# A change to a kernel

A Trainium2 kernel in raw Bass for eight cores. Each change is traced through the code before it is run; then its result is given, and at the end why.

## The inputs

From the reference program:

~~~python
D_MODEL = 1024
BATCH = 8
SEQ = 2048
DEPTH = 2
HEAD_DIM = 64
SWA_Q_HEADS = 8
SWA_KV_HEADS = 2
SWA_WINDOW = 128
MOBA_HEADS = 8
MOBA_BLOCK = 256
MOBA_TOPK = 3
MOBA_Q_CHUNK = 32
D_FF = 4 * D_MODEL
ROPE_THETA = 10000.0
NORM_EPS = 1e-6
NEG_INF = -1e30
SWA_Q_W = SWA_Q_HEADS * HEAD_DIM
SWA_KV_W = SWA_KV_HEADS * HEAD_DIM
MOBA_W = MOBA_HEADS * HEAD_DIM
IN_SPLITS = [SWA_Q_W, SWA_KV_W, SWA_KV_W, MOBA_W, MOBA_W, MOBA_W, D_MODEL, D_MODEL]
IN_W = int(sum(IN_SPLITS))
IN_OFFSETS = [int(o) for o in np.cumsum(IN_SPLITS)[:-1]]
_gather_bh = jax.vmap(jax.vmap(_take_blocks))
def setup_inputs(seed: int = 0) -> dict:
    key = jax.random.key(seed)
    ks = jax.random.split(key, 20)
    f32 = jnp.float32
    def nrm(k, shape, scale):
        return jax.random.normal(k, shape, f32) * scale
    x = jax.random.normal(ks[0], (BATCH, SEQ, D_MODEL), f32)
    c = jax.random.normal(ks[1], (BATCH, D_MODEL), f32)
    offs = jax.random.randint(ks[2], (BATCH, 1), 0, 1024, dtype=jnp.int32)
    positions = (jnp.arange(SEQ, dtype=jnp.int32)[None, :] + offs).astype(jnp.int32)
    return {
        "x": x,
        "c": c,
        "positions": positions,
        "rms_mix": 1.0 + nrm(ks[3], (DEPTH, D_MODEL), 0.05),
        "rms_mlp": 1.0 + nrm(ks[4], (DEPTH, D_MODEL), 0.05),
        "w_ada": nrm(ks[5], (DEPTH, D_MODEL, 6 * D_MODEL), 0.5 * D_MODEL ** -0.5),
        "b_ada": nrm(ks[6], (DEPTH, 6 * D_MODEL), 0.02),
        "w_in": nrm(ks[7], (DEPTH, D_MODEL, IN_W), D_MODEL ** -0.5),
        "q_norm_swa": 1.0 + nrm(ks[8], (DEPTH, HEAD_DIM), 0.05),
        "k_norm_swa": 1.0 + nrm(ks[9], (DEPTH, HEAD_DIM), 0.05),
        "q_norm_moba": 1.0 + nrm(ks[10], (DEPTH, HEAD_DIM), 0.05),
        "k_norm_moba": 1.0 + nrm(ks[11], (DEPTH, HEAD_DIM), 0.05),
        "swa_sinks": nrm(ks[12], (DEPTH, SWA_Q_HEADS), 0.5),
        "w_o_swa": nrm(ks[13], (DEPTH, SWA_Q_W, D_MODEL), SWA_Q_W ** -0.5),
        "w_o_moba": nrm(ks[14], (DEPTH, MOBA_W, D_MODEL), MOBA_W ** -0.5),
        "w_out": nrm(ks[15], (DEPTH, D_MODEL, D_MODEL), D_MODEL ** -0.5),
        "w_up": nrm(ks[16], (DEPTH, D_MODEL, D_FF), D_MODEL ** -0.5),
        "w_down": nrm(ks[17], (DEPTH, D_FF, D_MODEL), D_FF ** -0.5),
    }
~~~

## The kernel

This version passes the check below. Parts that the changes do not touch are left out, as marked.

~~~python
import numpy as np
from contextlib import ExitStack
import concourse.bass as bass
import concourse.mybir as mybir
from concourse.bass_utils import run_bass_kernel_spmd
F32 = mybir.dt.float32
BF16 = mybir.dt.bfloat16
I32 = mybir.dt.int32
AF = mybir.ActivationFunctionType
ALU = mybir.AluOpType
AX = mybir.AxisListType
D = 1024
SEQ = 2048
NT = 16
NS = 4
DFF = 4096
INW = 4352
EPS = 1e-6
NEG = -1.0e5
SCALE = 0.125
DSIZE = {F32: 4, BF16: 2, I32: 4}
TAB_SLACK = 4.0
ENGS = ['pe', 'act', 'dve', 'pool', 'sp']
class Sched:
    def __init__(self):
        self.ops = []
        self.last_writer = {}
        self.readers = {}
        self.last_dma = {}
        self.vt = 0.0
    def add(self, alts, reads=(), writes=(), dma_key=None, nbytes=0, tab=None):
        idx = len(self.ops)
# ... lines 33 to 59 left out
        self.ops.append(dict(alts=alts, eng=alts[0][0], fn=alts[0][1], dur=alts[0][2], deps=deps,
                             dma_key=dma_key, nbytes=nbytes, signal=False, vt=self.vt, tab=tab, tiles=tiles))
        return idx
    def window(self, first, t0, t1, last=None):
        ops = self.ops[first:last]
        total = sum(o['dur'] for o in ops) or 1.0
        acc = 0.0
        for o in ops:
            o['vt'] = t0 + (t1 - t0) * acc / total
            acc += o['dur']
    def schedule(self):
        ops = self.ops
# ... lines 72 to 88 left out
        def place(tile):
            if tile.line is not None and tile.line[tile.line[0]] is not tile:
                return None, 1e9
            if tile.more and sum(bank_free[b] < 1e8 for p in tile.allow for b in p) < 2:
                return None, 1e9
            best = None
            for p in tile.allow:
                f = max(bank_free[b] for b in p)
                if best is None or f < best[1]:
                    best = (p, f)
            return best
        def avail(i):
            r = ready_t[i]
            for tl in ops[i]['tiles']:
                if tl.banks is None:
                    r = max(r, place(tl)[1])
            return r
        self.switches = 0
        SEM = 0.08
        def landing(q, t, us):
            o = 'pool' if q == 'sp' else 'sp'
            dt = max(0.0, t - clock_b[0])
            a, b = sorted((q, o), key=lambda k: left_b[k])
            both = min(2 * left_b[a], dt)
            left_b[a] -= both / 2
            left_b[b] = max(0.0, left_b[b] - both / 2 - (dt - both))
            clock_b[0] = max(clock_b[0], t)
            left_b[q] += us
            return clock_b[0] + left_b[q] + min(left_b[o], left_b[q])
        def release(i):
            op = ops[i]
            if len(op['alts']) > 1:
                best = None
                for a in op['alts']:
                    c = max(ready_t[i], free[a[0]] + backlog[a[0]]) + a[2]
                    if best is None or c < best[0]:
                        best = (c, a)
                op['eng'], op['fn'], op['dur'] = best[1]
            backlog[op['eng']] += op['dur']
            pend[op['eng']].append((op['vt'], i))
# ... lines 129 to 203 left out
        self.ops = new
        self.last_writer = {k: pos[w] for k, w in self.last_writer.items()}
    def emit(self, nc, stack, final_wait_keys=()):
        ops = self.ops
# ... lines 208 to 214 left out
        def needs_edge(op, d):
            p = ops[d]
            return p['dma_key'] is not None or p['eng'] != op['eng'] or p['eng'] != 'pe'
# ... lines 218 to 230 left out
        sems = {e: stack.enter_context(nc.semaphore('s_' + e)) for e in ENGS if cnt[e] > 0}
        dsems = {k: stack.enter_context(nc.semaphore('d_%s' % k)) for k in dcnt}
# ... lines 233 to 236 left out
        for i, op in enumerate(ops):
# ... lines 238 to 250 left out
            for k, (v, d) in sorted(need.items(), key=lambda x: -x[1][1]):
                if kn.get(k, 0) >= v:
                    continue
                waits.append((k, v))
                for kk, vv in ops[d]['clock'].items():
                    if vv > kn.get(kk, 0):
# ... lines 257 to 261 left out
        block = stack.enter_context(nc.Block())
        def run(engname, eng):
            for i in per_eng[engname]:
                op = ops[i]
                for (kind, name), v in op['waits']:
                    eng.wait_ge(dsems[name] if kind == 'd' else sems[name], v)
                if op['fn'] is None:
                    continue
                ins = op['fn'](eng)
                if op['dma_key'] is not None:
                    ins.then_inc(dsems[op['dma_key']], 16)
                elif op['signal']:
                    ins.then_inc(sems[engname], 1)
        @block.tensor
        def _(e):
            run('pe', e)
        @block.scalar
        def _(e):
            run('act', e)
        @block.vector
        def _(e):
            run('dve', e)
        @block.gpsimd
        def _(e):
            run('pool', e)
        @block.sync
        def _(e):
            run('sp', e)
class Tile:
    gran = 2048
    def __init__(self, arena, allow, more, line):
        self.t = arena.t
        self.allow = allow
        self.more = more
        self.line = line
        if line is not None:
            line.append(self)
        self.banks = None
        self.left = 0
        self.end = 0.0
        self.name = self
    @property
    def base(self):
        return 0 if self.banks is None else self.banks[0] * 2048
    def view(self, shape, dt=F32, bank=0):
        return View(self, bank * 2048, tuple(shape), dt)
class Arena:
    base = 0
    def __init__(self, name, tensor, gran):
        self.name = name
        self.gran = gran
        self.t = {}
        for dt in (F32, BF16, I32):
            self.t[dt] = tensor if dt == tensor.dtype else tensor.bitcast(dt)
    def view(self, off, shape, dt):
        return View(self, off, tuple(shape), dt)
class View:
    def __init__(self, arena, off, shape, dt, p0=0, p1=128, idx=None, bc=None):
        self.arena, self.off, self.shape, self.dt = arena, off, shape, dt
        self.p0, self.p1 = p0, p1
        self.idx = idx if idx is not None else tuple(slice(0, n) for n in shape)
        self.bc = bc
    def __getitem__(self, key):
# ... lines 325 to 327 left out
        p0, p1 = self.p0, self.p1
        if isinstance(pk, slice) and pk != slice(None):
            p0, p1 = self.p0 + (pk.start or 0), self.p0 + pk.stop
        rest = list(key[1:])
        new = []
        ri = 0
        for cur in self.idx:
            if isinstance(cur, int):
                new.append(cur)
                continue
            if ri < len(rest):
                r = rest[ri]
                ri += 1
                if isinstance(r, int):
                    new.append(cur.start + r)
                else:
                    a = cur.start + (r.start or 0)
                    b = cur.start + (r.stop if r.stop is not None else cur.stop - cur.start)
                    new.append(slice(a, b))
            else:
                new.append(cur)
        return View(self.arena, self.off, self.shape, self.dt, p0, p1, tuple(new))
    def part(self, p0, p1):
        return View(self.arena, self.off, self.shape, self.dt, self.p0 + p0, self.p0 + p1, self.idx)
    @property
    def ap(self):
        esz = DSIZE[self.dt]
        n = int(np.prod(self.shape))
        e0 = (self.arena.base + self.off) // esz
        base = self.arena.t[self.dt][self.p0:self.p1, e0:e0 + n]
        if len(self.shape) > 1:
            names = ' '.join('d%d' % i for i in range(len(self.shape)))
            kw = {'d%d' % i: self.shape[i] for i in range(1, len(self.shape))}
            base = base.rearrange('p (%s) -> p %s' % (names, names), **kw)
        return base[(slice(None),) + tuple(self.idx)]
    @property
    def keys(self):
        esz = DSIZE[self.dt]
        strides = []
        s = esz
        for nn in reversed(self.shape):
            strides.append(s)
            s *= nn
        strides = strides[::-1]
        lo = self.off
        hi = self.off
        for i, cur in enumerate(self.idx):
            if isinstance(cur, int):
                lo += cur * strides[i]
                hi += cur * strides[i]
            else:
                lo += cur.start * strides[i]
                hi += (cur.stop - 1) * strides[i]
        hi += esz
        g = self.arena.gran
        halves = []
        if self.p0 < 64:
            halves.append(0)
        if self.p1 > 64:
            halves.append(1)
        return [(self.arena.name, gi, h) for gi in range(lo // g, (hi - 1) // g + 1) for h in halves]
class Raw:
    def __init__(self, ap, keys=()):
        self.ap = ap
        self.keys = list(keys)
TABS = {AF.Ln: 'ln', AF.Tanh: 'tanh', AF.Silu: 'silu', AF.Sin: 'sin'}
def _bc(v, where, n):
    a = v.ap
    dims = [list(x) for x in a.ap]
    dims.insert(where, [0, n])
    return Raw(bass.AP(a.tensor, a.offset, dims), v.keys)
def _host_consts():
    cb = np.zeros((128, 768), np.float32)
    cb[:, 0:128] = np.eye(128, dtype=np.float32)
    for m in range(128):
        if m % 64 < 32:
            cb[m + 32, 128 + m] = -1.0
        else:
            cb[m - 32, 128 + m] = 1.0
    cb[0:64, 256:320] = 1.0 / 64
    cb[64:128, 320:384] = 1.0 / 64
    cb[:, 384:512] = 1.0 / 1024
# ... lines 410 to 418 left out
    return cb, cf
XS0 = 0
RW = 65536
KV = 131072
TR = 172032
SB_BYTES = 212736
def build_program(L=2):
    nc = bass.Bass("TRN2", target_bir_lowering=False)
    x_d = nc.dram_tensor("x", [SEQ, D], F32, kind="ExternalInput").ap()
    out_d = nc.dram_tensor("out", [SEQ, D], F32, kind="ExternalOutput").ap()
    pos_d = nc.dram_tensor("pos", [SEQ], I32, kind="ExternalInput").ap()
    cT_d = nc.dram_tensor("cT", [128, 8], F32, kind="ExternalInput").ap()
    vec_d = nc.dram_tensor("vecs", [128, L * 68], F32, kind="ExternalInput").ap()
    sink_d = nc.dram_tensor("sinks", [L, 8], F32, kind="ExternalInput").ap()
    cb_d = nc.dram_tensor("cb", [128, 768], F32, kind="ExternalInput").ap()
    cf_d = nc.dram_tensor("cf", [128, 136], F32, kind="ExternalInput").ap()
    w_ada_d = nc.dram_tensor("w_ada", [L, D, 6 * D], F32, kind="ExternalInput").ap()
    w_in_d = nc.dram_tensor("w_in", [L, D, INW], F32, kind="ExternalInput").ap()
    w_oa_d = nc.dram_tensor("w_o_swa", [L, 512, D], F32, kind="ExternalInput").ap()
    w_ob_d = nc.dram_tensor("w_o_moba", [L, 512, D], F32, kind="ExternalInput").ap()
    w_out_d = nc.dram_tensor("w_out", [L, D, D], F32, kind="ExternalInput").ap()
    w_up_d = nc.dram_tensor("w_up", [L, D, DFF], F32, kind="ExternalInput").ap()
    w_dn_d = nc.dram_tensor("w_down", [L, DFF, D], F32, kind="ExternalInput").ap()
    xsp_d = [[nc.dram_tensor("xsp%d_%d" % (l, s), [128, 8, 512], F32, kind="Internal").ap() for s in range(NS)]
             for l in range(L)]
    cs_d = [nc.dram_tensor("cs%d" % s, [128, 1024], F32, kind="Internal").ap() for s in range(NS)]
    S = Sched()
    with ExitStack() as st:
        sbt = st.enter_context(nc.sbuf_tensor("SB", [128, SB_BYTES // 2], BF16))
        SBA = Arena('SB', sbt, 256)
        SBV = Arena('SBV', sbt, 8)
        PSA = Arena('PS', st.enter_context(nc.psum_tensor("PS", [128, 4096], F32)), 2048)
        def sb(off, shape, dt):
            return (SBV if TR <= off < TR + 6144 else SBA).view(off, shape, dt)
        lines = {}
        def tile(allow=None, more=False, line=None):
            return Tile(PSA, allow or pool_banks[0], more, lines.setdefault(line, [1]) if line else None)
        def ps(shape, dt=F32, allow=None, more=False, line=None):
            return tile(allow, more, line).view(shape, dt)
        def xslot(s):
            return sb(XS0 + s * 16384, (8, 512), F32)
        def ATs(s):
            return sb(XS0 + s * 16384, (8, 512), BF16)
        def hTs(s):
            return sb(XS0 + s * 16384 + 8192, (8, 512), BF16)
        identb = sb(TR, (128,), BF16)
        Rt = sb(TR + 256, (128,), BF16)
# ... lines 466 to 472 left out
        VB = TR + 2304
        def vec(l, off, n):
            return sb(VB + l * 1024 + off, (n,), F32)
        silc = sb(VB + 2048, (8,), BF16)
# ... lines 477 to 483 left out
        T0 = TR + 6144
# ... lines 485 to 503 left out
        csb = [sb(RW + 57344 + i * 4096, (2, 512), F32) for i in range(2)]
# ... lines 505 to 508 left out
        def nxt(name, lst):
            i = rot.get(name, 0)
            rot[name] = i + 1
            return lst[i % len(lst)]
        def fsize(v):
            a = v.ap
            n = 1
            for x in a.ap[1:] if hasattr(a, 'ap') else a.shape[1:]:
                n *= x[1] if hasattr(x, '__len__') else x
            return n
        def mms(items, after=()):
            r, w = list(after), []
            dur = 0.0
# ... lines 522 to 530 left out
            def fn(e, parts=parts):
                ins = None
                for o, l_, rr, a, b in parts:
                    ins = e.matmul(o.ap, l_.ap, rr.ap, start=a, stop=b)
                return ins
            S.add([('pe', fn, dur)], r, w)
        def mm(out, lhsT, rhs, start, stop):
            mms([(out, lhsT, rhs, start, stop)])
        def tr(out, in_, ident):
            S.add([('pe', lambda e, o=out, i=in_, d=ident: e.transpose(o.ap, i.ap, d.ap),
                    0.235 if in_.dt == F32 else 0.1)], list(in_.keys) + list(ident.keys), out.keys)
        def cost(eng, n, two=False, fast=1):
            if eng == 'act':
                return 0.175 + n * 0.000833
            if eng == 'dve':
                return 0.155 + n / 960.0 / fast
            return 0.25 + n * (0.0022 if two else 0.00155)
        def act(out, in_, func, bias=None, scale=1.0):
            r = list(in_.keys)
            kw = {'scale': scale}
            d = cost('act', fsize(in_))
            if bias is not None:
                r += list(bias.keys)
                kw['bias'] = bias.ap
                d += 0.09
            S.add([('act', lambda e, o=out, i=in_: e.activation(out=o.ap, in_=i.ap, func=func, **kw), d)],
                  r, out.keys, tab=TABS.get(func))
        def tt(out, in0, in1, op, engs=('dve',), fast=1):
            def fn(e, o=out, a=in0, b=in1):
                return e.tensor_tensor(out=o.ap, in0=a.ap, in1=b.ap, op=op)
            n = fsize(out)
            S.add([(g, fn, cost(g, n, True, fast)) for g in engs], list(in0.keys) + list(in1.keys), out.keys)
        def ts(out, in0, s1, s2, op0, op1=None, engs=('dve',), fast=1):
            r = list(in0.keys)
            a1, a2 = s1, s2
            if isinstance(s1, (View, Raw)):
                r += list(s1.keys)
                a1 = s1.ap
            if isinstance(s2, (View, Raw)):
                r += list(s2.keys)
                a2 = s2.ap
            def fn(e, o=out, a=in0):
                if op1 is None:
                    return e.tensor_scalar(out=o.ap, in0=a.ap, scalar1=a1, scalar2=None, op0=op0)
                return e.tensor_scalar(out=o.ap, in0=a.ap, scalar1=a1, scalar2=a2, op0=op0, op1=op1)
            S.add([(g, fn, cost(g, fsize(out), False, fast)) for g in engs], r, out.keys)
        def stt(out, in0, sc, in1, op0, op1):
            r = list(in0.keys) + list(in1.keys)
            a = sc
            if isinstance(sc, (View, Raw)):
                r += list(sc.keys)
                a = sc.ap
            S.add([('dve', lambda e, o=out, x=in0, y=in1: e.scalar_tensor_tensor(
                out=o.ap, in0=x.ap, scalar=a, in1=y.ap, op0=op0, op1=op1), cost('dve', fsize(out)) + 0.05)], r, out.keys)
        def cp(out, in_, engs=('dve',), fast=1):
            alts = []
            n = fsize(out)
            for g in engs:
                if g == 'act':
                    alts.append((g, lambda e, o=out, i=in_: e.copy(out=o.ap, in_=i.ap), cost(g, n)))
                else:
                    alts.append((g, lambda e, o=out, i=in_: e.tensor_copy(out=o.ap, in_=i.ap), cost(g, n, False, fast)))
            S.add(alts, in_.keys, out.keys)
        def reduce(out, in_):
            S.add([('dve', lambda e, o=out, i=in_: e.tensor_reduce(out=o.ap, in_=i.ap, axis=AX.X, op=ALU.add),
                    cost('dve', fsize(in_)))], in_.keys, out.keys)
        def memset(out, val, eng='dve'):
            S.add([(eng, lambda e, o=out.ap: e.memset(o, val), cost(eng, fsize(out)))], (), out.keys)
        dmac = {'sp': 0, 'pool': 0}
        def dma(out, in_, eng='sp', key=None, after=()):
            n = 128 * 4 * fsize(out if isinstance(out, View) else in_)
            if key is None:
                dmac[eng] += 1
                key = '%s%d' % (eng, dmac[eng] % 28)
            S.add([(eng, lambda e, o=out.ap, i=in_.ap: e.dma_start(out=o, in_=i), 0.45 if eng == 'sp' else 1.0)],
                  list(in_.keys) + list(after), out.keys, dma_key=key, nbytes=n)
        def wdma(dst, src2d):
            dma(dst, Raw(src2d.rearrange("(kc p) c -> p kc c", p=128)), 'pool')
        ALL = [(b,) for b in range(8)]
        pool_banks = [ALL]
        def at(t):
            S.vt = t
        at(-100.0)
        dma(sb(TR + 1536, (136,), F32), Raw(cf_d), 'sp')
        dma(cin, Raw(cT_d), 'sp')
        for l in range(L):
            dma(vec(l, 0, 68), Raw(vec_d[:, l * 68:(l + 1) * 68]), 'sp')
        dma(esink, Raw(sink_d.rearrange("l h -> (l h)").partition_broadcast(128)), 'sp')
        dma(sb(TR, (768,), BF16), Raw(cb_d), 'pool')
        act(silc, cin, AF.Silu)
        act(esink, esink, AF.Exp)
        for g in range(2):
            cp(esk[g * 64:(g + 1) * 64], SBV.view(esink.off, (L, 2, 4), F32)[g * 64:(g + 1) * 64, :, g])
        memset(kmpad, 0.0)
        def modv(l):
            return vec(l, 272, 48)
        def A1(l):
            return vec(l, 464, 8)
        def A2(l):
            return vec(l, 496, 8)
        def GAIN(l, i):
            return vec(l, 64 + i, 1) if False else sb(VB + l * 1024 + (64 + i) * 4, (1,), F32)
        def ada_group(l, g, wA):
            c0 = g * 2
            dma(wA, Raw(w_ada_d[l, :, c0 * 128:(c0 + 2) * 128].rearrange("(kc p) c -> p kc c", p=128)), 'pool')
            pm = ps((2,), more=True, line='ada')
            for j in range(2):
                for k in range(8):
                    mm(pm[:, j:j + 1], wA[:, k, j * 128:(j + 1) * 128], silc[:, k:k + 1], k == 0, k == 7)
            tt(modv(l)[:, c0:c0 + 2], pm, vec(l, 16, 48) if False else sb(VB + l * 1024 + (16 + c0) * 4, (2,), F32),
               ALU.add)
        def ada_fin(l, part):
            mv = modv(l)
            if part == 0:
                stt(A1(l), mv[:, 8:16], 1.0, sb(VB + l * 1024, (8,), F32), ALU.add, ALU.mult)
            else:
                stt(A2(l), mv[:, 32:40], 1.0, sb(VB + l * 1024 + 32, (8,), F32), ALU.add, ALU.mult)
                ts(mv[:, 16:24], mv[:, 16:24], 0.5, None, ALU.mult)
        def load_w1(l, t):
            at(t)
            w = dict(kb=sb(RW, (8, 512), BF16), vb=sb(RW + 8192, (8, 512), BF16),
                     qa=sb(RW + 16384, (8, 512), BF16), qb=sb(RW + 24576, (8, 512), BF16), kva=wkva)
            wdma(w['kva'], w_in_d[l, :, 512:768])
            wdma(w['kb'], w_in_d[l, :, 1280:1792])
            wdma(w['vb'], w_in_d[l, :, 1792:2304])
            nat = sb(KV + 32768, (8, 512), BF16)
            wdma(nat, w_in_d[l, :, 0:512])
            n5 = sb(KV + 32768, (8, 2, 4, 64), BF16)
            q5 = sb(RW + 16384, (8, 4, 2, 64), BF16)
            for g in range(2):
                cp(q5[:, :, :, g], n5[:, :, g], engs=('dve', 'pool'), fast=4)
            wdma(w['qb'], w_in_d[l, :, 768:1280])
            return w
        adab = [sb(T0 + 18176 + i * 4096, (8, 256), BF16) for i in range(3)]
        xin = [sb(KV + i * 4096, (8, 128), F32) for i in range(8)]
        def load_x(t, after=()):
            xi = xin[t % 8]
            dma(xi, Raw(x_d[t * 128:(t + 1) * 128, :].rearrange("p (a b) -> p a b", b=128)), 'sp', after=after)
            s, tq = t // 4, t % 4
            xs = xslot(s)
            for hb in range(2):
                pv = ps((4, 128))
                for kk in range(4):
                    tr(pv[:, kk], xi[:, hb * 4 + kk], identf)
                cp(xs[:, hb * 4:hb * 4 + 4, tq * 128:(tq + 1) * 128], pv, engs=('act', 'dve'))
        def rope_table(s):
            P0 = KV + 32768
            posi, x = sb(P0, (512,), I32), sb(P0 + 2048, (512,), F32)
            C, Ci = sb(P0 + 4096, (512,), F32), sb(P0 + 6144, (512,), I32)
            cs = csb[s] if s < 2 else sb(XS0 + 3 * 16384 + (s - 2) * 4096, (2, 512), F32)
            B_, A_ = cs[:, 0], cs[:, 1]
            C1 = 6.28125
            C2 = float(2 * np.pi - 6.28125)
            TWO_PI = float(2 * np.pi)
            dma(posi, Raw(pos_d[s * 512:(s + 1) * 512].partition_broadcast(128)), 'sp')
            cp(x, posi)
            ts(x, x, invf, None, ALU.mult)
            ts(C, x, 1.0 / TWO_PI, None, ALU.mult)
            cp(Ci, C)
            cp(C, Ci)
            stt(A_, C, -C1, x, ALU.mult, ALU.add)
            stt(A_, C, -C2, A_, ALU.mult, ALU.add)
            ts(C, A_, float(np.pi), None, ALU.is_gt)
            stt(A_, C, -TWO_PI, A_, ALU.mult, ALU.add)
            ts(B_, A_, float(np.pi / 2), None, ALU.add)
            ts(C, B_, float(np.pi), None, ALU.is_gt)
            stt(B_, C, -TWO_PI, B_, ALU.mult, ALU.add)
            act(A_, A_, AF.Sin)
            act(B_, B_, AF.Sin)
            dma(Raw(cs_d[s], ['cs%d' % s]), cs.arena.view(cs.off, (1024,), F32), 'sp')
        for t in range(4):
            at(-90.0 + t)
            load_x(t)
        at(-95.0)
        for s in range(NS):
            rope_table(s)
        at(-80.0)
        first = [sb(RW + 32768 + i * 4096, (2048,), BF16) for i in range(6)] + [
            sb(T0 + 12288, (2048,), BF16), sb(T0 + 18176, (2048,), BF16)]
        for k in range(8):
            dma(first[k], Raw(w_ada_d[0, k * 128:(k + 1) * 128, 0:2048]), 'pool')
        pm0 = ps((16,))
        for k in range(8):
            for j in range(16):
                mm(pm0[:, j:j + 1], first[k][:, j * 128:(j + 1) * 128], silc[:, k:k + 1], k == 0 and j == 0, k == 7 and j == 15)
        tt(modv(0)[:, 0:16], pm0, sb(VB + 16 * 4, (16,), F32), ALU.add)
        ada_fin(0, 0)
        W1 = load_w1(0, -70.0)
        gates = [first[5].keys, W1['kb'].keys, W1['vb'].keys]
        for t in range(4, NT):
            at(-60.0 + t)
            load_x(t, gates[t // 4 - 1])
        pool_banks[0] = ALL
        def spill(l, s):
            dma(Raw(xsp_d[l][s], ['xsp%d_%d_%d' % (l, s, j) for j in range(8)]), xslot(s), 'sp')
        def norm(s, acol, bcol, dest, order):
            xs = xslot(s)
            nrm_r = nm_r
            pm = ps((512,), more=True, line='norm')
            for n_, k in enumerate(order):
                def f_act(e, o=dest[:, k].ap, i=xs[:, k].ap):
                    return e.activation(out=o, in_=i, func=AF.Square)
                def f_tt(e, o=dest[:, k].ap, i=xs[:, k].ap):
                    return e.tensor_tensor(out=o, in0=i, in1=i, op=ALU.mult)
                S.add([('act', f_act, cost('act', 512)), ('pool', f_tt, cost('pool', 512, True))],
                      xs[:, k].keys, dest[:, k].keys)
            for n_, k in enumerate(order):
                mms([(pm, Oones, dest[:, k], n_ == 0, n_ == 7)], dest.keys if n_ == 0 else ())
            act(nrm_r, pm, AF.Ln, bias=epsc)
            act(nrm_r, nrm_r, AF.Exp, scale=-0.5)
            for k in order:
                t_ = nm_t
                stt(t_, xs[:, k], acol[:, k:k + 1], nrm_r, ALU.mult, ALU.mult)
                o, b = dest[:, k], bcol[:, k:k + 1]
                def f_id(e, o=o.ap, i=t_.ap, b=b.ap):
                    return e.activation(out=o, in_=i, func=AF.Identity, bias=b)
                def f_ts(e, o=o.ap, i=t_.ap, b=b.ap):
                    return e.tensor_scalar(out=o, in0=i, scalar1=b, scalar2=None, op0=ALU.add)
                S.add([('act', f_id, cost('act', 512) + 0.09), ('pool', f_ts, cost('pool', 512))],
                      list(t_.keys) + list(b.keys), o.keys)
        def norm_in_place(s, acol, bcol):
            xs, dest = xslot(s), hTs(s)
            nrm_r = nxt('nr', nrm_rs)
            pm = ps((512,))
            for k in range(8):
                q = nxt('sqt', sqtmp2)
                def f_act(e, o=q.ap, i=xs[:, k].ap):
                    return e.activation(out=o, in_=i, func=AF.Square)
                def f_tt(e, o=q.ap, i=xs[:, k].ap):
                    return e.tensor_tensor(out=o, in0=i, in1=i, op=ALU.mult)
                S.add([('act', f_act, cost('act', 512)), ('pool', f_tt, cost('pool', 512, True))],
                      xs[:, k].keys, q.keys)
                mm(pm, Oones, q, k == 0, k == 7)
            act(nrm_r, pm, AF.Ln, bias=epsc)
            act(nrm_r, nrm_r, AF.Exp, scale=-0.5)
            for k in range(7, -1, -1):
# ... lines 767 to 769 left out
                def f_id(e, o=o.ap, i=t_.ap, b=b.ap):
                    return e.activation(out=o, in_=i, func=AF.Identity, bias=b)
                def f_ts(e, o=o.ap, i=t_.ap, b=b.ap):
                    return e.tensor_scalar(out=o, in0=i, scalar1=b, scalar2=None, op0=ALU.add)
                S.add([('act', f_id, cost('act', 512) + 0.09), ('pool', f_ts, cost('pool', 512))],
                      list(t_.keys) + list(b.keys), o.keys)
        sqtmp2 = [sb(T0 + o, (512,), BF16) for o in (6144, 7168, 12288, 13312)]
        def qk_item(wcols, s, gain, dest, cs):
            h = hTs(s)
            sq_, xn_, r_, t_ = nxt('qk', qkset)
            pin = ps((512,), more=True, line='qk')
            for k in range(8):
                mm(pin, wcols(k), h[:, k], k == 0, k == 7)
            act(sq_, pin, AF.Square)
            pm = ps((512,))
            mm(pm, Bones, sq_, True, True)
            act(r_, pm, AF.Ln, bias=epsc)
            act(r_, r_, AF.Exp, scale=-0.5)
            stt(xn_, pin, gain, r_, ALU.mult, ALU.mult)
            pr = ps((512,))
            mm(pr, Rt, xn_, True, True)
            tt(t_, xn_, cs[:, 0], ALU.mult, engs=('dve', 'pool'))
            tt(r_, pr, cs[:, 1], ALU.mult)
            tt(dest, t_, r_, ALU.add, engs=('dve', 'pool'))
        kept = [2]
        def load_cs(s):
            c = csb[s % 2]
            if kept[0] > 0:
                kept[0] -= 1
                return c
            dma(c.arena.view(c.off, (1024,), F32), Raw(cs_d[s], ['cs%d' % s]), 'sp')
            return c
        def v_block(s, tq, w):
            h = hTs(s)
            c = s * 4 + tq
            tsl = slice(tq * 128, (tq + 1) * 128)
            pva = ps((128,))
            for k in range(8):
                mm(pva, h[:, k, tsl], w['kva'][:, k, 128:256], k == 0, k == 7)
            cp(vst[:, c, 0:128], pva, engs=('act', 'dve'))
            pvb = ps((512,))
            for k in range(8):
                mm(pvb, h[:, k, tsl], w['vb'][:, k], k == 0, k == 7)
            cp(vst[:, c, 128:640], pvb, engs=('act', 'dve'))
        def kv_stage(l, s, w):
            cs = load_cs(s)
            norm_in_place(s, A1(l), modv(l)[:, 0:8])
            sl = slice(s * 512, (s + 1) * 512)
            qk_item(lambda k: w['kva'][:, k, 0:128], s, GAIN(l, 1), kaT[:, sl], cs)
            for p in range(4):
                v_block(s, p, w)
                qk_item(lambda k, p=p: w['kb'][:, k, p * 128:(p + 1) * 128], s, GAIN(l, 3), kbT[:, p, sl], cs)
            for b in range(2 * s, 2 * s + 2):
                if b > 6:
                    continue
                reduce(kmean[:, :, b:b + 1], kbT[:, :, b * 256:(b + 1) * 256])
                for p in range(4):
                    for hf in range(2):
                        h = 2 * p + hf
                        ts(kmpad[hf * 64:(hf + 1) * 64, p, h * 8 + b:h * 8 + b + 1],
                           kmean[hf * 64:(hf + 1) * 64, p, b:b + 1], 1.0 / 256, None, ALU.mult)
        def q_stage(l, s, w):
            cs = load_cs(s)
            A = ATs(s)
            for p in range(4):
                qk_item(lambda k, p=p: w['qa'][:, k, p * 128:(p + 1) * 128], s, GAIN(l, 0), A[:, p], cs)
            for p in range(4):
                qk_item(lambda k, p=p: w['qb'][:, k, p * 128:(p + 1) * 128], s, GAIN(l, 2), A[:, 4 + p], cs)
        def gate_bias(s):
            A = ATs(s)
            bt = biasT[s % 2]
            for tq in range(4):
                qsl = slice(tq * 128, (tq + 1) * 128)
                nb = (s * 4 + tq) // 2
                pgt = tile(SC1, line='sc')
                pg = pgt.view((64,))
                for p in range(4):
                    mm(pg, A[:, 4 + p, qsl], kmpad[:, p], p == 0, p == 3)
                cp(gsb, pgt.view((8, 8)))
                memset(biasq, NEG)
                cmpv = sb(cmpo, (8, nb, nb), F32)
                rkv = SBV.view(rkf.off, (8, nb), F32)
                g_ = gsb[:, :, 0:nb]
                tt(cmpv, _bc(g_, 2, nb), _bc(g_, 3, nb), ALU.is_gt)
                reduce(rkv, cmpv)
                ts(rkv, rkv, -2.0, 0.0, ALU.add, ALU.max)
                for dd in range(2):
                    ts(biasq[:, dd, :, 0:nb], rkv, NEG, None, ALU.mult)
                    memset(biasq[:, dd, :, nb:nb + 1], 0.0)
                pt = ps((128,), BF16, SC1, line='sc')
                tr(pt, SBV.view(biasq.off, (128,), BF16), identb)
                cp(bt[:, qsl], pt)
            return bt
        SC1 = [(0,), (1,), (2,), (3,)]
        SC2 = [(0, 1), (2, 3)]
        def att_stage(l, s):
            A = ATs(s)
# ... lines 867 to 869 left out
            def values(pn, pd, v, p_, q0, first, last):
                for o, w_ in ((pn, v), (pd, lambda hf: ones64)):
                    mms([(o[hf * 64:(hf + 1) * 64, q0:512], w_(hf), p_[:, hf, q0:512], first, last)
                         for hf in range(2)])
            for tq in range(4):
                i = s * 4 + tq
                qsl = slice(tq * 128, (tq + 1) * 128)
                chunks = [i - 1, i] if i > 0 else [i]
                tn, td = tile([(4,)], line='num'), tile([(5,)], line='den')
                pn, pd = tn.view((512,)), td.view((512,))
                for ci, c in enumerate(chunks):
                    ts_ = tile(SC2, line='sc')
                    sc = ts_.view((2, 4, 128))
                    ksl = slice(c * 128, (c + 1) * 128)
                    mms([(sc[:, g], kaT[g * 64:(g + 1) * 64, ksl], A[g * 64:(g + 1) * 64, 0:4, qsl], True, True)
                         for g in range(2)])
                    p_ = nxt('pb', Pb)
                    act(p_, ts_.view((2, 512)), AF.Exp, scale=SCALE)
                    p8 = SBA.view(p_.off, (8, 128), BF16)
                    tt(p8, p8, _bc(mL if c == i else mU, 1, 8), ALU.mult, engs=('dve',), fast=2)
                    values(pn, pd, lambda g, c=c: vst[:, c, g * 64:(g + 1) * 64], p_, 0, ci == 0, ci == len(chunks) - 1)
# ... lines 891 to 925 left out
        def load_c(l, t):
            at(t)
            w = dict(g=[sb(RW + o, (8, 512), BF16) for o in (0, 32768, 8192, 40960)],
                     oa=sb(RW + 16384, (4, 1024), BF16), ob=sb(RW + 24576, (4, 1024), BF16),
                     out=[sb(RW + 49152 + q * 8192, (8, 512), BF16) for q in range(2)])
            for q in (0, 2):
                wdma(w['g'][q], w_in_d[l, :, 2304 + q * 512:2304 + (q + 1) * 512])
            for g in range(2):
                dma(w['oa'][g * 64:(g + 1) * 64],
                    Raw(w_oa_d[l, g * 256:(g + 1) * 256, :].rearrange("(p d) c -> d p c", d=64)), 'pool')
            wdma(w['ob'], w_ob_d[l])
            for q in (1, 3):
                wdma(w['g'][q], w_in_d[l, :, 2304 + q * 512:2304 + (q + 1) * 512])
            for q in range(2):
                wdma(w['out'][q], w_out_d[l, :, q * 512:(q + 1) * 512])
            return w
        def c_mix(s, w, mx):
            A, h = ATs(s), hTs(s)
            for j in range(8):
                q, jc = j // 4, (j % 4) * 128
                for gi, (wo, a0) in enumerate((('oa', 0), ('ob', 4))):
# ... lines 947 to 949 left out
                    act(ctmp[gi], p1, AF.Tanh, scale=0.5)
                    p3 = ps((512,), line='c')
                    for k in range(4):
                        mm(p3, w[wo][:, k, j * 128:(j + 1) * 128], A[:, a0 + k], k == 0, k == 3)
                    stt(ctmp[gi], ctmp[gi], 1.0, p3, ALU.add, ALU.mult)
                tt(mx[:, j], ctmp[0], ctmp[1], ALU.add, engs=('dve', 'pool'))
        def c_out(l, s, w, mx):
            xs = xslot(s)
            for h_ in range(2):
                js = slice(h_ * 4, h_ * 4 + 4)
                dma(xs[:, js], Raw(xsp_d[l][s][:, js], ['xsp%d_%d_%d' % (l, s, j) for j in range(h_ * 4, h_ * 4 + 4)]),
                    'sp')
            for j in range(8):
                q, jc = j // 4, (j % 4) * 128
                p5 = ps((512,), line='c')
                for k in range(8):
                    mm(p5, w['out'][q][:, k, jc:jc + 128], mx[:, k], k == 0, k == 7)
                stt(xs[:, j], p5, modv(l)[:, 16 + j:17 + j], xs[:, j], ALU.mult, ALU.add)
        def load_mlp(l, g, t):
            at(t)
            bo = RW + (g % 2) * 32768
            up = [sb(bo + q * 8192, (8, 512), BF16) for q in range(2)]
            dn = [sb(bo + 16384 + q * 8192, (8, 512), BF16) for q in range(2)]
            for q in range(2):
                wdma(up[q], w_up_d[l, :, g * 1024 + q * 512:g * 1024 + (q + 1) * 512])
            for q in range(2):
                wdma(dn[q], w_dn_d[l, g * 1024:(g + 1) * 1024, q * 512:(q + 1) * 512])
            return up, dn
        def h2(s):
            return sb(KV + s * 8192, (8, 512), BF16)
        def mlp_up(s, up, u):
            for f in range(8):
                pu = ps((512,), line='mlp')
                for k in range(8):
                    mm(pu, up[f // 4][:, k, (f % 4) * 128:(f % 4 + 1) * 128], h2(s)[:, k], k == 0, k == 7)
                sq = nxt('sq', sqs)
                act(sq, pu, AF.Square)
                stt(u[:, f], pu, 0.0, sq, ALU.is_gt, ALU.mult)
        def mlp_down(l, s, dn, u):
            xs = xslot(s)
            for j in range(8):
                pd = ps((512,), line='mlp')
                for f in range(8):
                    mm(pd, dn[j // 4][:, f, (j % 4) * 128:(j % 4 + 1) * 128], u[:, f], f == 0, f == 7)
                stt(xs[:, j], pd, modv(l)[:, 40 + j:41 + j], xs[:, j], ALU.mult, ALU.add)
        ostage = [sb(RW + i * 16384, (4, 8, 128), F32) for i in range(2)]
        adam = [sb(KV + 32768 + i * 4096, (8, 256), BF16) for i in range(2)]
        outkeys = []
        def store_out(s):
            xo = ostage[s % 2]
            xs = xslot(s)
            step = 8 if s < 3 else 2
            for j in range(8):
                pv = ps((4, 128))
                for tq in range(4):
                    tr(pv[:, tq], xs[:, j, tq * 128:(tq + 1) * 128], identf)
                cp(xo[:, :, j], pv, engs=('act', 'dve'))
                if (j + 1) % step == 0:
                    j0 = j + 1 - step
                    key = 'out%d_%d' % (s, j0)
                    for tq in range(4):
                        t = s * 4 + tq
                        outkeys.append('%s_%d' % (key, tq))
                        dma(Raw(out_d[t * 128:(t + 1) * 128, j0 * 128:(j + 1) * 128].rearrange(
                            "p (a b) -> p a b", b=128), ['%s_%d' % (key, tq)]), xo[:, tq, j0:j + 1], 'sp',
                            key='xo%d' % (tq % 4))
        T = 0.0
        for l in range(L):
            if l == 0:
                for s in range(NS):
                    spill(0, s)
            for s in range(NS):
                i0 = len(S.ops)
                kv_stage(l, s, W1)
                S.window(i0, T + s * 17.0, T + s * 17.0 + 20.0)
                if l == 0:
                    i0 = len(S.ops)
                    for g in range(8 + 4 * s, 12 + 4 * s):
                        ada_group(0, g, adab[g % 3])
                    if s == 3:
                        ada_fin(0, 1)
                    S.window(i0, T + s * 17.0, T + s * 17.0 + 17.0)
            for s in range(2):
                i0 = len(S.ops)
                q_stage(l, s, W1)
                S.window(i0, T + 68.0 + 19.0 * s, T + 87.0 + 19.0 * s)
            pool_banks[0] = [(6,), (7,)]
            for s in range(2, NS):
                i0 = len(S.ops)
                q_stage(l, s, W1)
                S.window(i0, T + 40.0 + 33.0 * s, T + 73.0 + 33.0 * s)
            WC = load_c(l, T + 60.0)
            at_t = [(106, 130), (130, 175), (175, 245), (245, 400)]
            c_t = [(230, 290), (290, 345), (345, 400), (400, 428)]
            def c_window(fn, t0, t1, *args):
                i0 = len(S.ops)
                fn(*args)
                S.window(i0, T + t0, T + t1)
            for s in range(NS):
                i0 = len(S.ops)
                att_stage(l, s)
                S.window(i0, T + at_t[s][0], T + at_t[s][1])
                if s > 0:
                    t0, t1 = c_t[s - 1]
                    c_window(c_mix, t0, t0 * 0.3 + t1 * 0.7, s - 1, WC, mixs[0])
                    if s < 3:
                        c_window(c_out, t0 * 0.3 + t1 * 0.7, t1, l, s - 1, WC, mixs[0])
            pool_banks[0] = ALL
            c_window(c_mix, 400, 428, 3, WC, mixs[1])
            c_window(c_out, 428, 442, l, 2, WC, mixs[0])
            c_window(c_out, 442, 456, l, 3, WC, mixs[1])
            T += 456.0
            MW = load_mlp(l, 0, T - 60.0)
            for s in range(NS):
                i0 = len(S.ops)
                norm(s, A2(l), modv(l)[:, 24:32], h2(s), range(8))
                S.window(i0, T - 56.0 + 28.0 * s, T - 36.0 + 28.0 * s)
            un = 0
            for g in range(4):
                if g < 3:
                    MN = load_mlp(l, g + 1, T - 40.0)
                elif l + 1 < L:
                    W1 = load_w1(l + 1, T - 40.0)
                for s in range(NS):
                    i0 = len(S.ops)
                    u = ubuf[un % 2]
                    un += 1
                    mlp_up(s, MW[0], u)
                    S.window(i0, T, T + 14.0)
                    i0 = len(S.ops)
                    mlp_down(l, s, MW[1], u)
                    S.window(i0, T + 14.0, T + 28.0)
                    if l + 1 < L:
                        i0 = len(S.ops)
                        m = g * 4 + s
                        for n_ in range(24 * m // 12, min(24, 24 * (m + 1) // 12)):
                            ada_group(l + 1, n_, adam[n_ % 2])
                            if n_ == 7:
                                ada_fin(l + 1, 0)
                            if n_ == 23:
                                ada_fin(l + 1, 1)
                        S.window(i0, T, T + 28.0)
                    if g == 3:
                        i0 = len(S.ops)
                        if l + 1 < L:
                            spill(l + 1, s)
                        else:
                            store_out(s)
                        S.window(i0, T + 28.0, T + 45.0)
                    T += 28.0
                if g < 3:
                    MW = MN
        S.schedule()
        S.emit(nc, st, final_wait_keys=outkeys)
# ... lines 1104 to 1106 left out
def _prog():
    if 'p' not in _cache:
        _cache['p'] = build_program()
    return _cache['p']
def _in_maps(x, c, positions, rms_mix, rms_mlp, b_ada, q_norm_swa, k_norm_swa, q_norm_moba, k_norm_moba,
             swa_sinks, weights):
    cb, cf = _host_consts()
    L = 2
# ... lines 1115 to 1126 left out
    for b in range(x.shape[0]):
# ... lines 1128 to 1130 left out
        m.update(weights)
        maps.append(m)
    return maps
def kernel(x, c, positions, rms_mix, rms_mlp, w_ada, b_ada, w_in, q_norm_swa, k_norm_swa,
           q_norm_moba, k_norm_moba, swa_sinks, w_o_swa, w_o_moba, w_out, w_up, w_down):
    f = lambda a: np.ascontiguousarray(np.asarray(a, dtype=np.float32))
    x = f(x)
    weights = dict(w_ada=f(w_ada), w_in=f(w_in), w_o_swa=f(w_o_swa), w_o_moba=f(w_o_moba),
                   w_out=f(w_out), w_up=f(w_up), w_down=f(w_down))
    args = (f(c), np.asarray(positions), f(rms_mix), f(rms_mlp), f(b_ada), f(q_norm_swa), f(k_norm_swa),
            f(q_norm_moba), f(k_norm_moba), f(swa_sinks), weights)
    n = x.shape[0]
    maps = _in_maps(x, *args)
    res = run_bass_kernel_spmd(_prog(), maps, core_ids=list(range(n)))
    return np.stack([np.asarray(r["out"], dtype=np.float32) for r in res.results], axis=0)
~~~

## The check

Each version is built for the chip and then run in the instruction-level simulator with its race detector on. The run must end, and the outputs must be finite and agree with the reference within bounds. A version can fail by a data race, a semaphore race, a deadlock, NaN or inf, wrong values, a read of memory that it has not written, or a refusal by the build. The simulator fills memory that was never written with NaN and refuses most reads of bytes that still belong to an earlier tile. The race detector takes semaphore waits and drains, with what follows from them, as order. Queue order serves between TensorE's matmuls and transposes, except in the row-tile case below; on another engine it does not order a compute instruction's write after an earlier compute instruction's read, whatever the distance. It also counts as data races, when nothing orders them, two engines on one PSUM bank and 32-partition quadrant, reads included; two matmuls from different row tiles of one tiling mode into one bank and quadrant; and two Pool instructions in which different Q7 cores both read or both write the same 16 partitions, the cores being counted from each operand's start partition. A wait on an engine's compute instruction covers its earlier compute instructions. Most reads of SBUF or PSUM bytes last written under another tensor's name are refused, padding included.

## Change 1, to the kernel above

~~~diff
--- before.py
+++ after.py
@@ -662,7 +662,7 @@
             wdma(w['qb'], w_in_d[l, :, 768:1280])
             return w
         adab = [sb(T0 + 18176 + i * 4096, (8, 256), BF16) for i in range(3)]
-        xin = [sb(KV + i * 4096, (8, 128), F32) for i in range(8)]
+        xin = [sb((XS0 + 3 * 16384 if i < 4 else RW) + i * 4096, (8, 128), F32) for i in range(8)]
         def load_x(t, after=()):
             xi = xin[t % 8]
             dma(xi, Raw(x_d[t * 128:(t + 1) * 128, :].rearrange("p (a b) -> p a b", b=128)), 'sp', after=after)
@@ -673,17 +673,21 @@
                 for kk in range(4):
                     tr(pv[:, kk], xi[:, hb * 4 + kk], identf)
                 cp(xs[:, hb * 4:hb * 4 + 4, tq * 128:(tq + 1) * 128], pv, engs=('act', 'dve'))
+        posi = sb(XS0 + 2 * 16384, (4, 512), I32)
+        def load_pos(h):
+            n = slice(h * 1024, (h + 1) * 1024)
+            dma(posi[:, 2 * h:2 * h + 2], Raw(pos_d[n].partition_broadcast(128).rearrange("p (a b) -> p a b", b=512)),
+                'sp')
         def rope_table(s):
-            P0 = KV + 32768
-            posi, x = sb(P0, (512,), I32), sb(P0 + 2048, (512,), F32)
-            C, Ci = sb(P0 + 4096, (512,), F32), sb(P0 + 6144, (512,), I32)
-            cs = csb[s] if s < 2 else sb(XS0 + 3 * 16384 + (s - 2) * 4096, (2, 512), F32)
+            P0 = KV + 32768 if s % 2 == 0 else XS0 + 2 * 16384 + 8192
+            x = sb(P0, (512,), F32)
+            C, Ci = sb(P0 + 2048, (512,), F32), sb(P0 + 4096, (512,), I32)
+            cs = csb[s] if s < 2 else sb(T0 + 18176 + (s - 2) * 4096, (2, 512), F32)
             B_, A_ = cs[:, 0], cs[:, 1]
             C1 = 6.28125
             C2 = float(2 * np.pi - 6.28125)
             TWO_PI = float(2 * np.pi)
-            dma(posi, Raw(pos_d[s * 512:(s + 1) * 512].partition_broadcast(128)), 'sp')
-            cp(x, posi)
+            cp(x, posi[:, s])
             ts(x, x, invf, None, ALU.mult)
             ts(C, x, 1.0 / TWO_PI, None, ALU.mult)
             cp(Ci, C)
@@ -697,13 +701,20 @@
             stt(B_, C, -TWO_PI, B_, ALU.mult, ALU.add)
             act(A_, A_, AF.Sin)
             act(B_, B_, AF.Sin)
-            dma(Raw(cs_d[s], ['cs%d' % s]), cs.arena.view(cs.off, (1024,), F32), 'sp')
+            return cs
+        def keep_table(s, cs, after=()):
+            dma(Raw(cs_d[s], ['cs%d' % s]), cs.arena.view(cs.off, (1024,), F32), 'sp', after=after)
+        at(-96.0)
+        load_pos(0)
         for t in range(4):
             at(-90.0 + t)
             load_x(t)
-        at(-95.0)
+        tabs = []
         for s in range(NS):
-            rope_table(s)
+            at(-95.0 if s < 2 else 6.0)
+            if s == 2:
+                load_pos(1)
+            tabs.append(rope_table(s))
         at(-80.0)
         first = [sb(RW + 32768 + i * 4096, (2048,), BF16) for i in range(6)] + [
             sb(T0 + 12288, (2048,), BF16), sb(T0 + 18176, (2048,), BF16)]
@@ -720,7 +731,9 @@
         for t in range(4, NT):
             at(-60.0 + t)
             load_x(t, gates[t // 4 - 1])
-        pool_banks[0] = ALL
+        at(5.0)
+        for s in (2, 3, 0, 1):
+            keep_table(s, tabs[s], W1['kb'].keys)
         def spill(l, s):
             dma(Raw(xsp_d[l][s], ['xsp%d_%d_%d' % (l, s, j) for j in range(8)]), xslot(s), 'sp')
         def norm(s, acol, bcol, dest, order):
@@ -803,11 +816,11 @@
             h = hTs(s)
             c = s * 4 + tq
             tsl = slice(tq * 128, (tq + 1) * 128)
-            pva = ps((128,))
+            pva = ps((128,), more=True, line='v')
             for k in range(8):
                 mm(pva, h[:, k, tsl], w['kva'][:, k, 128:256], k == 0, k == 7)
             cp(vst[:, c, 0:128], pva, engs=('act', 'dve'))
-            pvb = ps((512,))
+            pvb = ps((512,), more=True, line='v')
             for k in range(8):
                 mm(pvb, h[:, k, tsl], w['vb'][:, k], k == 0, k == 7)
             cp(vst[:, c, 128:640], pvb, engs=('act', 'dve'))
~~~

### Trace

1. The diff, in order.
 - `xin`: slots 0-3 move to `XS0 + 49152 + i*4096` (x slot 3), slots 4-7 to `RW + i*4096`.
 - `posi`: one (4,512) I32 buffer at x slot 2, filled by two `load_pos` DMAs.
 - `rope_table`: scratch at `KV+32768` for even s and at `XS0+40960` for odd s; `cs` for s>=2 at `T0+18176+(s-2)*4096`; the store to `cs_d` moves out.
 - `keep_table`: stores the tables, called after the `load_x` loop with `after=W1['kb'].keys`.
 - The rope loop: new times, and `load_pos(1)` at s==2. `pool_banks[0] = ALL` goes; it repeated the earlier value.
 - `v_block`: `pva` and `pvb` get `more=True, line='v'`.

2. `xin` slots 0-3 lie in x slot 3, bytes 49152-65535. Does a slot get overwritten by the transposed x before it is read? `load_x(t)` writes slot `t//4`. Slot 3 is written by t = 12..15, which read `xin[4..7]`. The last users of `xin[0..3]` are t = 8..11, added before t = 12. Their transposes read the same 256-byte granules that the t = 12 copies write, so `keys` carries the dependency. This half closes.

3. `xin` slots 4-7: i=4 gives RW+16384, i=5 RW+20480, i=6 RW+24576, i=7 RW+28672, each 8*128*4 = 4096 bytes. The range is RW+16384 to RW+32767. Who else uses it? `load_w1` has `qa=sb(RW + 16384, (8, 512), BF16)` and `qb=sb(RW + 24576, (8, 512), BF16)`, 8192 bytes each. The overlap is exact: `xin[4..5]` is `qa`, `xin[6..7]` is `qb`.

4. Which write comes last? `W1 = load_w1(0, -70.0)` is added first: the `cp(q5...)` pair fills `qa` and the last `wdma` fills `qb`. After it comes `for t in range(4, NT)`.
 - First trip t=4: `xi = xin[4]`, a DMA into RW+16384.
 - Middle trip t=9: `xin[1]`, x slot 3.
 - Last trip t=15: `xin[7]`, a DMA into RW+28672.
 All views are in `SBA` (RW is outside TR..TR+6144), so the keys are equal. The body of `add` is left out; the printed `last_writer` and `readers` show dependencies taken in order of addition. With those, the x DMA follows the weight write. The gates name `first[5]`, `kb` and `vb` only, and could not save the weights in any case. The virtual times -70 and -60+t agree with that order.

5. Does something refill `qa` or `qb` before `q_stage(0, s, W1)`? `load_w1` runs again only at `g == 3` for layer 1; `load_c` writes those bytes after the q stages. So `wcols(k)` in `q_stage` reads fp32 rows of x, tiles 12 to 15, as bf16 pairs.

6. What values result? The high half of each fp32 word is an ordinary bf16. The low half is 16 low mantissa bits of a random normal, effectively arbitrary. Its exponent field is all ones in about 1 case of 256, which is inf or NaN. One low-half column of `qa` contracts over 1024 entries, so about four such entries are expected per column, and arbitrary exponents elsewhere reach about 1e38. The matmul into `pin` thus gives inf or NaN in many output rows; `Square`, `Ln`, `Exp` and the product with `pin` do not remove NaN. Scores, `Exp`, the value matmuls and `xs` inherit it. The bytes belong to the one tensor `SB` and have been written, so no unwritten or foreign-name read is involved.

7. `posi` in x slot 2: 4*512*4 = 8192 bytes, and odd scratch follows at +8192 for 6144 bytes, ending at 14336 of 16384. x slot 2 is written by t = 8..11, added after all four tables, so the granules order them. `posi[:, s]` is read after its half is loaded: `load_pos(0)` covers 0 and 1, `load_pos(1)` covers 2 and 3. The destination is (128,2,512), and the rearranged broadcast source has the same shape. This closes.

8. `cs` for s=2 at T0+18176, 4096 bytes. `first[7]` is `sb(T0 + 18176, (2048,), BF16)`, 4096 bytes: the same place. `rope_table(2)` is added first, then the `first[k]` DMAs, then `keep_table(2)`. So `first[7]` overwrites the sine and cosine, and `keep_table(2, ...)` stores `w_ada` rows in `cs_d[2]`. After two kept uses, `load_cs(2)` fetches that. Two ordinary bf16 values read as one fp32 are finite and small, so this second fault alone gives wrong values, through the queries and keys of tokens 1024-1535. The table for s=3, at T0+22272, lies above `first[7]` and meets `adab[1]`, whose first use is added later, so it survives.

9. Tables 0 and 1 sit at RW+57344 and RW+61440, above `first[5]`, which ends at RW+57344; their stores precede later writers. The extra `kb` keys in `after` are a backward dependency and form no cycle.

10. `v_block`: line 'v' asks for tiles in order, and `pva` is added before `pvb`. `more=True` asks for two free banks of the eight in ALL during `kv_stage`; 'norm', 'qk' and 'ada' lines already work under that rule. The lines of `schedule` that release a tile are partly left out; the printed part shows no contradiction.

11. `load_pos` and `keep_table` DMAs rotate over 28 `sp` semaphores; how reuse of one is ordered lies in left-out lines of `add` and `emit`. The Trainium skill's page "DMA: Bandwidth & Descriptors" warns that two DMAs in flight on one semaphore can satisfy a wait early. The diff does not touch that rotation's mechanism, and nothing printed points to a fault there.

12. Weighing: the overwrites in steps 4 and 8 are ordered by dependencies, so they are not races. Both occur on every schedule. The clobbered `qa` and `qb` inject non-finite numbers into every query projection of layer 0, which outweighs the finite error of the s=2 table. The forecast is NaN or inf.

Verdict before the run: it produces NaN or inf (chance of passing: 3 in 100).

### Result

The version produced NaN or inf.

~~~text
NonfiniteError: SB has 37 nan elements, 0.225830078125%
~~~

## Trying a fix

Steps 3 to 6 found it: 37 of 16384 is 0.2258%, the share expected in one 128 by 128 bf16 `wcols(k)` read from `qa` or `qb` holding fp32 x. `xin[4..7]` needs bytes already dead, and step 8's table a place outside `first[7]`.

~~~diff
--- before.py
+++ after.py
@@ -663,5 +663,5 @@
             return w
         adab = [sb(T0 + 18176 + i * 4096, (8, 256), BF16) for i in range(3)]
-        xin = [sb((XS0 + 3 * 16384 if i < 4 else RW) + i * 4096, (8, 128), F32) for i in range(8)]
+        xin = [sb((XS0 + 3 * 16384 if i < 4 else RW + 16384) + i * 4096, (8, 128), F32) for i in range(8)]
         def load_x(t, after=()):
             xi = xin[t % 8]
@@ -683,5 +683,5 @@
             x = sb(P0, (512,), F32)
             C, Ci = sb(P0 + 2048, (512,), F32), sb(P0 + 4096, (512,), I32)
-            cs = csb[s] if s < 2 else sb(T0 + 18176 + (s - 2) * 4096, (2, 512), F32)
+            cs = csb[s] if s < 2 else sb(T0 + 22272 + (s - 2) * 4096, (2, 512), F32)
             B_, A_ = cs[:, 0], cs[:, 1]
             C1 = 6.28125
~~~

`xin[4..7]` now covers RW+32768 to RW+49151, which is `first[0..3]`, read by the `pm0` matmuls before t = 4 is added and rewritten only by `load_c`. Tables 2 and 3 take the bytes of `adab[1]` and `adab[2]`, first used after `keep_table`. The remaining risk is the new schedule: x copies for slot 2 hold PSUM banks until the late tables finish, but those tables need no bank. A pass is likely. Chance of passing: 83 in 100.

The patched version passed the check.

The run confirms the two moves together; neither was tested alone, and the patched version was not run on a chip. The patch cures the overlap and keeps the change, giving up `xin` on the query weights' bytes and table 2 on those of `first[7]`, with table 3 moved to the bytes of `adab[2]`. The message names only `SB`; that the block was read from `qa` or `qb` is inferred from its size and from the order of the writes. Two statements need correcting. "the share expected" would be about 32 of 16384, or 0.195%, against 37 seen. "rewritten only by `load_c`" is false: `load_x` and `load_mlp` also write there.

## Why change 1 failed

The rule comes from the code: the last writer added before a read supplies its bytes, and the derived dependencies only put the writers in that order. In the earlier kernel `xin` lay at KV to KV+32767, clear of RW, so no x tile could land on a query weight.

The same rule covers the table for s=2, which must outlive every write added before `keep_table` stores it. Before the change it lay in x slot 3, clear of `first[7]`.

A chip would multiply by the same wrong bytes, so it is harmed too (not run).

The trace in hindsight. Steps 3 to 6 decided it. The result settles the doubt about order in step 4, which leaned on the left-out body of `add`: x did land after the weights. The second fault, `first[7]` over `rope_table(2)` at T0+18176, was masked by the NaN and was not run alone; the patched version does not have it, because table 2 now starts at T0+22272. Steps 10 and 11 rested on left-out lines of `schedule`, `add` and `emit`. The patched version keeps the `v` line and the `load_pos` and `keep_table` DMAs and passes, so neither made this check fail, though the left-out mechanisms remain unread.

To carry over. When a staging buffer moves onto other bytes, list every view of those bytes and check, in the order of addition, that no write through one view falls between a write through another and the last read of the bytes they share, since derived dependencies order the overwrite silently instead of preventing it.
